# A change to a kernel

A Trainium2 kernel in Tile. Each change is traced through the code before it is run; then its result is given, and at the end why.

## The inputs

From the reference program:

~~~python
D_MODEL = 1024
BATCH = 1
SEQ = 2048
DEPTH = 1
DEC_BATCH = 1
DEC_SEQ = 512
PAST_LEN = 128
GRID_W = 64
D_MIX = D_MODEL
N_MIXERS = 4
GROUP_W = D_MIX // N_MIXERS
HEAD_DIM = 64
GROUP_HEADS = GROUP_W // HEAD_DIM
EPS = 1e-6
SGU_CHUNK = 128
DN_HEADS = GROUP_HEADS
DN_DK = HEAD_DIM
DN_DV = HEAD_DIM
DN_CHUNK = 64
CONV_K = 5
DN_CONV_CH = DN_HEADS * (2 * DN_DK + DN_DV)
ATT_HEADS = GROUP_HEADS
ATT_KV_HEADS = 2
ATT_QBLOCK = 128
ROPE_THETA = 10000.0
ROPE_AXIS_DIM = HEAD_DIM // 2
ROPE_FREQS = ROPE_AXIS_DIM // 2
POOL_WINDOWS = (2, 4, 8, 16)
POOL_GROUP = GROUP_W // len(POOL_WINDOWS)
IN_WIDTHS = (
    GROUP_W, GROUP_W, GROUP_W,
    DN_HEADS * DN_DK, DN_HEADS * DN_DK, DN_HEADS * DN_DV,
    DN_HEADS * DN_DV, 2 * DN_HEADS, 2 * DN_HEADS,
    ATT_HEADS * HEAD_DIM, ATT_KV_HEADS * HEAD_DIM,
    ATT_KV_HEADS * HEAD_DIM, ATT_HEADS * HEAD_DIM,
    GROUP_W, GROUP_W,
)
IN_COLS = sum(IN_WIDTHS)
kernel_name = "hybrid_parallel_group_encoder"
~~~

The reference program's inputs, by name, type and shape:

~~~text
x_prompt: float32 [1, 2048, 1024]
x_sample: float32 [1, 512, 1024]
norm_w: float32 [1, 1024]
w_in: float32 [1, 1024, 3088]
sgu_w: float32 [1, 4, 128, 128]
sgu_b: float32 [1, 4, 128]
conv_w: float32 [1, 5, 768]
a_log: float32 [1, 2, 4]
dt_bias: float32 [1, 2, 4]
dn_norm_w: float32 [1, 64]
q_norm_w: float32 [1, 64]
k_norm_w: float32 [1, 64]
pool_w: float32 [1, 4, 64, 64]
pool_scale: float32 [1, 256]
w_out: float32 [1, 1024, 1024]
~~~

## The kernel

This version passes the check below. Parts that the changes do not touch are left out, as marked.

~~~python
from contextlib import ExitStack
import concourse.bass as bass
import concourse.tile as tile
from concourse import mybir
from concourse._compat import with_exitstack
F32 = mybir.dt.float32
F16 = mybir.dt.float16
I32 = mybir.dt.int32
AF = mybir.ActivationFunctionType
ALU = mybir.AluOpType
AX = mybir.AxisListType
PSUM = bass.MemoryType.PSUM
DRAM = bass.MemoryType.DRAM
WS = 256.0
IWS = 1.0 / WS
MS = 1.0 / 16.0
EPS = 1e-6
KSC = 16.0
SSC = 8.0
DSC = 16.0
EARLY = 4
NAA = 5
LAG = 4
KBV = 1
E8 = 4
CVA = 0
REST = 28
PST = 1
LOWER = -2000000
NBB = 0
PAIR = ""
ZT = "tmp"
RT = "tmp"
MID = 3
URG = 4000000
MAGIC = float(0x5F3759DF)
PASS = (("C", "D", "E", "cz1", "cz0"), ("QA", "QB", "az0", "au0", "bz1"), ("dz1", "dz0", "bz0", "az1", "au1"))
class Trunk:
    BANKS = dict(A=("a0", "a1"), B=("b0", "b1"), C=("c",), CE=("c", "e"), D=("d0", "d1"), E=("e",),
                 S=("a0", "a1", "b1"), O=("b0",), M=("c", "d1", "d0"), X=("e",), P=("a0", "a1", "e"),
                 AA=("a0", "a1", "d0"), F=("a0", "a1"), NA=("a0", "a1"), B0=("b0", "b1", "c", "e"), S0=("a0", "a1"), M0=("c", "b1"), X0=("e",),
                 M2=("c", "d1"), X1=("e", "d0"), X2=("e", "d0", "a0", "a1", "b1", "c"), S2=("a0", "a1", "b1"))
    def __init__(self, tc, NP, NS, ins, outs):
        self.tc, self.nc = tc, tc.nc
        self.I, self.O = ins, outs
        self.turn, self.pools = {}, []
        self.NP, self.NS = NP, NS
        self.T = NP + NS
        self.NB, self.NT = self.T // 512, self.T // 128
        self.seqs = [(0, NP), (NP, NS)]
        self.first = {s // 512 for s, n in self.seqs}
        self.last = {(s + n) // 512 - 1 for s, n in self.seqs}
    def rsqrt_pool(self, pool, y, x, shape, tag):
        G, V = self.nc.gpsimd, self.nc.vector
        t = pool.tile(shape, F32, tag=tag + "_t", name=tag + "_t", bufs=2)
        V.tensor_scalar(y.bitcast(I32), x.bitcast(I32), -0.5, MAGIC, op0=ALU.mult, op1=ALU.add)
        for _ in range(3):
            G.tensor_tensor(t, y, y, op=ALU.mult)
            G.tensor_tensor(t, t, x, op=ALU.mult)
            G.tensor_scalar(t, t, -0.5, 1.5, op0=ALU.mult, op1=ALU.add)
            G.tensor_tensor(y, t, y, op=ALU.mult)
    def rsqrt(self, pool, y, x, shape, tag):
        V = self.nc.vector
        t = pool.tile(shape, F32, tag=tag + "_t", name=tag + "_t", bufs=2)
        V.tensor_scalar(y.bitcast(I32), x.bitcast(I32), -0.5, MAGIC, op0=ALU.mult, op1=ALU.add)
        for _ in range(3):
            V.tensor_tensor(t, y, y, op=ALU.mult)
            V.scalar_tensor_tensor(t, t, -0.5, x, op0=ALU.mult, op1=ALU.mult)
            last = V.scalar_tensor_tensor(y, t, 1.5, y, op0=ALU.add, op1=ALU.mult)
        return last.ins
    def pool(self, ctx, name, bufs=1, side="left"):
        p = ctx.enter_context(self.tc.tile_pool(name=name, bufs=bufs, side=side, reuse_waits="tile"))
        self.pools.append((name, p))
        return p
    def split3(self, parts, x, V=None):
        V = V or self.nc.vector
        for i, p in enumerate(parts):
            V.tensor_copy(p, x)
            if i < 2:
                V.tensor_tensor(x, x, p, op=ALU.subtract)
    def bank(self, tag, shape, name):
        g = self.BANKS[tag]
        self.turn[tag] = self.turn.get(tag, -1) + 1
        return self.ps.tile(shape, F32, tag=g[self.turn[tag] % len(g)], name=name, bufs=1)
    def split_w(self, pool, src, cols, tag, stage=None):
        nc = self.nc
        t = pool.tile([128, 2, 8, cols], F16, tag=tag, name=tag)
        for c in range(0, cols, 128):
            n = min(128, cols - c)
            w = self.stage() if stage is None else stage
            nc.sync.dma_start(w[:, :, :n], src[:, c:c + n].rearrange("(k p) c -> p k c", p=128))
            self.split_w_sb(t[:, :, :, c:c + n], w[:, :, :n])
        return t
    def stage(self):
        return self.st.tile([128, 8, 128], F32, tag="wst", name="wst")
    def split_w_sb(self, t, w):
        nc = self.nc
        nc.scalar.activation(t[:, 0], w, AF.Copy, scale=WS)
        nc.vector.scalar_tensor_tensor(t[:, 1], w, WS, t[:, 0], op0=ALU.mult, op1=ALU.subtract)
    def mm_fm(self, ps, w, x):
        *_, last = self.mm_parts(ps, w, x)
        return last
    def mm_parts(self, ps, w, x):
        for k in range(8):
            for i, (a, b) in enumerate(((0, 0), (1, 0), (0, 1))):
                xk = x[k][:, b, :] if isinstance(x, list) else x[:, b, k, :]
                mm = self.nc.tensor.matmul(ps, w[:, a, k, :], xk, start=k + i == 0, stop=k == 7 and i == 2)
            yield mm.ins
    def mm_fm2(self, ps, w, x, mid=None):
        for k in range(8):
            for p, v in zip(ps, w):
                for i, (a, b) in enumerate(((0, 0), (1, 0), (0, 1))):
                    mm = self.nc.tensor.matmul(p, v[:, a, k, :], x[k][:, b, :], start=k + i == 0, stop=k == 7 and i == 2)
            if mid and k == MID:
                mid(mm.ins)
        return mm.ins
    def consts(self, ctx):
        tc, nc, I = self.tc, self.nc, self.I
        self.cp = cp = self.pool(ctx, "const")
        self.nw = cp.tile([128, 8], F32, name="nw")
        self.ident = cp.tile([128, 128], F32, name="ident")
        self.ps = ctx.enter_context(tc.tile_pool(name="psum", bufs=1, space=PSUM))
        self.dram = ctx.enter_context(tc.tile_pool(name="dram", bufs=1, space=DRAM))
        NB, NT = self.NB, self.NT
        d = self.dram
        self.XS = [d.tile([128, 2, 8, 512], F16, name=f"xs{b}") for b in range(NB)]
        self.KX = [d.tile([4, 3, 64, 4, 2, 128], F16, name=f"kx{b}") for b in range(NB)]
        self.KV = [d.tile([4, 128, 512], F32, name=f"kv{b}") for b in range(NB)]
        self.MIX = [[d.tile([128, 2, 512], F16, name=f"mix{b}_{f}") for f in range(8)] for b in range(NB)]
        self.DG = [d.tile([128, 1024], F32, name=f"dg{b}") for b in range(NB)]
        self.XL = [d.tile([128, 1024], F32, name=f"xl{b}") for b in range(NB)]
        self.OD = [d.tile([128, 4, 256], F32, name=f"od{b}") for b in range(NB)]
        self.AT = [[d.tile([128, 2, 512], F16, name=f"at{t}_{i}") for i in range(2)] for t in range(NT)]
        self.SZ = [[d.tile([128, 512], F32, name=f"sz{b}_{f}") for f in range(4)] for b in range(NB)]
        self.QS = [d.tile([2, 4, 64, 512], F16, name=f"qs{b}") for b in range(NB)]
        self.KS = [d.tile([2, 2, 64, 512], F16, name=f"ks{b}") for b in range(NB)]
        self.TT = [[d.tile([128, 2, 512], F16, name=f"tt{t}_{i}") for i in range(2)] for t in range(NT)]
        self.DIF = [[d.tile([128, 512], F32, name=f"dif{b}_{f}") for f in range(2)] for b in range(NB)]
        self.MXD = [[d.tile([128, 512], F32, name=f"mxd{b}_{f}") for f in range(2)] for b in range(NB)]
        self.VT = [d.tile([128, 4, 260], F16, name=f"vt{b}") for b in range(NB)]
        self.LCJ = cp.tile([128, NT, 8], F32, name="lcj")
        self.C16 = cp.tile([128, NT, 3, 8], F16, name="c16")
        self.EG = [cp.tile([128, NT, 4], F32, name=f"eg{i}") for i in range(2)]
        self.NEG = [cp.tile([128, NT, 4], F32, name=f"neg{i}") for i in range(2)]
        self.KDS = [cp.tile([128, NT, 4], F32, name=f"kds{i}") for i in range(2)]
        self.EGT = cp.tile([128, NT, 8], F32, name="egt")
        self.RQK = cp.tile([128, NT, 8], F32, name="rqk")
    def load(self, name, shape, src=None, pool=None):
        t = (pool or self.cp).tile(shape, F32, tag=name, name=name)
        self.nc.sync.dma_start(t, self.I[name] if src is None else src)
        return t
    def late_consts(self, p):
        nc, I, cp = self.nc, self.I, self.cp
# ... lines 154 to 159 left out
        for i, n in enumerate(("negf", "negb")):
            t = cp.tile([128, 128], F16, tag=n + "h", name=n)
            nc.gpsimd.dma_start(t, I[n])
            self.neg.append(t)
        self.id16 = cp.tile([128, 128], F16, name="id16")
        nc.vector.tensor_copy(self.id16, self.ident)
        self.dnw = cp.tile([128, 1], F32, name="dnw")
# ... lines 167 to 169 left out
        self.sel = cp.tile([24, 8], F16, name="sel")
        nc.gpsimd.dma_start(self.sel, I["sel"])
    def phase1(self):
        tc, nc, I = self.tc, self.nc, self.I
        V, A, G, PE = nc.vector, nc.scalar, nc.gpsimd, nc.tensor
        NB = self.NB
        with ExitStack() as ctx:
            P = lambda n, b: self.pool(ctx, n, b, "right")
            xp, ho, sp, rp = P("x1", 5), P("h1o", 1), P("s1", 2), P("raw", 2)
            wp, he, ep, gp = P("w1", 1), P("h1e", 1), P("e1", 2), P("gt", 1)
            W, C = {}, {}
            def get_w(c, stage=None):
                if c not in W:
                    if c == "tm":
                        W[c] = self.split_w(wp, I["wtm"], 400, "wtm")
                    else:
                        W[c] = self.split_w(wp, I["wg1"][:, c * 128:(c + 1) * 128], 128, f"w1_{c}", stage)
                return W[c]
            def sgu_consts():
                C["w"] = sgu = gp.tile([128, 4, 128], F32, name="sgu")
                nc.sync.dma_start(sgu, I["sguT"])
                C["b"] = sgb = gp.tile([128, 2, 128], F32, name="sgb")
                for h in range(4):
                    nc.sync.dma_start(sgb[(h % 2) * 64:(h % 2) * 64 + 64, h // 2, :],
                                      I["sgu_b"][h:h + 1, :].to_broadcast([64, 128]))
            raws, sums = {}, {}
            def row_sums(b):
                ss = sums[b] = sp.tile([128, 4], F32, tag="ssx", name="ssx")
                for tt in range(4):
                    t0 = b * 512 + tt * 128
                    xm = sp.tile([128, 1024], F32, tag="xm", name="xm")
                    nc.sync.dma_start(xm, I["x"][t0:t0 + 128, :])
                    A.activation(xm, xm, AF.Square, accum_out=ss[:, tt:tt + 1])
            def load_x(b):
                xt = []
                def load_xt(k):
                    if b == 0 and k > 4:
                        xk = ep.tile([128, 512], F32, tag="cv", name="xt") if k < 7 else \
                            ep.tile([128, 512], F32, tag="sq", name="xt", bufs=1)
                    else:
                        xk = xp.tile([128, 512], F32, tag="xt", name="xt")
                    nc.sync.dma_start(xk, I["xT"][k * 128:(k + 1) * 128, b * 512:(b + 1) * 512])
                    xt.append(xk)
                if b == 0:
                    r0 = rp.tile([128, 6, 516], F32, tag="raw", name="sq0")
                    x0 = rp.tile([128, 6, 516], F32, tag="raw", name="sq1")
# ... lines 216 to 232 left out
                    ss = sp.tile([128, 4], F32, tag="ss0", name="ss0")
# ... lines 234 to 241 left out
                r = sp.tile([128, 4], F32, tag="rx", name="rx")
# ... lines 243 to 247 left out
                xs = (ho if b % 2 else he).tile([128, 2, 8, 512], F16, tag="xs", name="xs")
# ... lines 249 to 257 left out
            def conv(b):
# ... lines 259 to 261 left out
                for ct in range(6):
                    cv = ep.tile([128, 512], F32, tag="cv", name="cv")
# ... lines 264 to 270 left out
                    if ct < 4:
                        s, pair = 1 - ct // 2, ct % 2
                        dst = cv if s else ep.tile([128, 512], F32, tag=f"k{pair}", name="k", bufs=1)
# ... lines 274 to 276 left out
                        hl = ep.tile([128, 2, 512], F16, tag="hl", name="hl")
# ... lines 278 to 286 left out
                        sq = ep.tile([128, 512], F32, tag="sq", name="sq", bufs=1)
# ... lines 288 to 291 left out
                    else:
                        v = ep.tile([128, 512], F32, tag=f"v{ct}", name="v", bufs=1)
                        C["silu"] = A.activation(v, cv, AF.Silu).ins
                        vs.append(v)
                x8 = ep.tile([128, 4, 8], F32, tag="x8", name="x8")
                V.tensor_scalar(x8[:, :, 4:8], sq_ps, EPS, None, op0=ALU.add)
                kv = ep.tile([128, 4, 2, 4, 64], F32, tag="kv", name="kv", bufs=1)
                heads = lambda x: x.rearrange("p (a b) d -> p a b d", a=2)
                turned = lambda x: x.rearrange("p b a d -> p a b d")
                def turn(t2, parts):
                    tp = self.bank("B", [128, 2, 2, 2, 64], "tp")
                    for i in range(2):
                        for pr in range(2):
                            tt = 2 * t2 + i
                            PE.transpose(tp[:, i, pr].rearrange("p a d -> p (a d)"),
                                         parts[pr][:, tt * 128:(tt + 1) * 128], self.ident)
                    return tp
                for t2 in range(2):
                    tp = turn(t2, keys)
                    sq = ep.tile([128, 2, 4, 64], F32, tag="sq", name="sqk", bufs=1)
# ... lines 312 to 320 left out
                vsc = ep.tile([128, 4, 4], F32, tag="vsc", name="vsc")
# ... lines 322 to 330 left out
            def qkv(b, xs):
                raw = rp.tile([128, 6, 516], F32, tag="raw", name="raw")
# ... lines 333 to 346 left out
            def tmajor(b, xs):
                w = get_w("tm")
                av = ep.tile([128, 4, 256], F32, tag="av", name="av", bufs=1)
                vt = ep.tile([128, 4, 2, 130], F16, tag="vt", name="vt", bufs=1)
# ... lines 351 to 368 left out
                sq = sp.tile([128, 16, 64], F32, tag="xm", name="sqa")
                A.activation(sq.rearrange("p a d -> p (a d)"), av.rearrange("p a d -> p (a d)"), AF.Square)
                s4 = sp.tile([128, 16], F32, tag="s4", name="s4")
                V.tensor_reduce(s4, sq, axis=AX.X, op=ALU.add)
                V.tensor_scalar(s4, s4, 1.0 / 64.0, EPS, op0=ALU.mult, op1=ALU.add)
                r4 = ep.tile([128, 16], F32, tag="r4", name="r4")
# ... lines 375 to 378 left out
            def sgu_mix(b, av):
                for ft in range(2):
                    mx = self.bank("D", [128, 4, 128], "mx")
                    for tt in range(4):
                        for hh in range(2):
                            h = 2 * ft + hh
                            PE.matmul(mx[hh * 64:(hh + 1) * 64, tt, :], av[:, tt, h * 64:(h + 1) * 64],
                                      C["w"][:, h, :], start=True, stop=True)
                    t1 = ep.tile([128, 4, 128], F32, tag="sq", name="t1", bufs=1)
                    V.tensor_tensor(t1, mx, C["b"][:, ft:ft + 1, :].to_broadcast([128, 4, 128]), op=ALU.add)
                    nc.sync.dma_start(self.MXD[b][ft], t1.rearrange("p t i -> p (t i)"))
            self.BA = gp.tile([128, self.NT, 16], F32, name="ba")
            self.ones = gp.tile([128, 128], F32, name="ones")
# ... lines 392 to 394 left out
            early = ho.tile([128, 2, 8, 512], F16, tag="xs", name="early").bitcast(F32).rearrange(
# ... lines 396 to 416 left out
    def gates(self, p):
        tc, nc, I = self.tc, self.nc, self.I
        V, A, G, PE = nc.vector, nc.scalar, nc.gpsimd, nc.tensor
        n, ts = self.NT, slice(0, self.NT)
        sh = [128, n, 8]
        be, al = self.BA[:, ts, 0:8], self.BA[:, ts, 8:16]
        T = lambda name, shape: p.tile(shape, F32, tag=name, name=name)
        dt = T("dt", [128, 8])
        nc.sync.dma_start(dt, I["dt_bias"].rearrange("(o c) -> o c", o=1).to_broadcast([128, 8]))
        na = T("na", [128, 8])
        nc.sync.dma_start(na, I["a_log"].rearrange("(o c) -> o c", o=1).to_broadcast([128, 8]))
        A.activation(na, na, AF.Exp)
        b = T("b", sh)
        V.tensor_scalar(b, be, -80.0, -1.0, op0=ALU.max, op1=ALU.mult)
        A.activation(b, b, AF.Exp)
        V.tensor_scalar(b, b, 1.0, None, op0=ALU.add)
        V.reciprocal(b, b)
        xa, e, u, l = (T(name, sh) for name in ("xa", "e", "u", "l"))
        bc = lambda t: t.unsqueeze(1).to_broadcast(sh)
        V.tensor_tensor(xa, al, bc(dt), op=ALU.add)
        V.scalar_tensor_tensor(e, xa, -1.0, xa, op0=ALU.mult, op1=ALU.min)
        A.activation(e, e, AF.Exp)
        V.tensor_scalar(u, e, 1.0, None, op0=ALU.add)
        A.activation(l, u, AF.Ln)
        V.scalar_tensor_tensor(u, u, -1.0, e, op0=ALU.add, op1=ALU.subtract)
        V.tensor_tensor(l, l, u, op=ALU.subtract)
        V.scalar_tensor_tensor(l, xa, 0.0, l, op0=ALU.max, op1=ALU.add)
        g = l
        V.scalar_tensor_tensor(g, l, -1.0, bc(na), op0=ALU.mult, op1=ALU.mult)
        rk = self.RQK[:, ts, 0:4]
        rk2 = T("rk2", [128, n, 4])
        V.tensor_tensor(rk2, rk, rk, op=ALU.mult)
        lams = b
        V.tensor_tensor(lams.rearrange("p t (i h) -> p t i h", i=2), b.rearrange("p t (i h) -> p t i h", i=2),
                        rk2.unsqueeze(2).to_broadcast([128, n, 2, 4]), op=ALU.mult)
        lcj = self.LCJ[:, ts]
        V.tensor_scalar(lcj, lams, 1e-37, None, op0=ALU.max)
        ln = A.activation(lcj, lcj, AF.Ln).ins
        with tc.issue_after(ln):
            for i in range(2):
                lam = lams[:, :, i * 4:i * 4 + 4]
                for m, dst in ((self.mg[i], self.EG[i]), (self.lg[i], self.KDS[i])):
                    q = self.bank("D", [128, n, 4], "gq")
                    PE.matmul(q, m, g[:, :, i * 4:i * 4 + 4], start=True, stop=True)
                    A.activation(dst[:, ts], q, AF.Exp)
                q = self.bank("D", [128, n, 4], "gc")
                PE.matmul(q, self.mc[i], g[:, :, i * 4:i * 4 + 4], start=True, stop=True)
                V.tensor_tensor(lcj[:, :, i * 4:i * 4 + 4], lcj[:, :, i * 4:i * 4 + 4], q, op=ALU.subtract)
                c = T("c", [128, n, 4])
                V.tensor_copy(c, q)
                self.split3([self.C16[:, ts, k, i * 4:i * 4 + 4] for k in range(3)], c)
                V.tensor_scalar(self.EG[i][:, ts], self.EG[i][:, ts], 1.0 / (KSC * SSC), None, op0=ALU.mult)
                V.tensor_scalar(self.NEG[i][:, ts], self.EG[i][:, ts], -1.0, None, op0=ALU.mult)
                V.scalar_tensor_tensor(self.KDS[i][:, ts], self.KDS[i][:, ts], DSC, lam, op0=ALU.mult, op1=ALU.mult)
            q = self.bank("D", [128, n, 8], "gtot")
            PE.matmul(q.rearrange("p t c -> p (t c)"), self.ones, g.rearrange("p t c -> p (t c)"), start=True, stop=True)
            A.activation(self.EGT[:, ts], q, AF.Exp)
    SRC = ("bz0", "bz1", "QA", "QB", "C", "D", "cz0", "cz1", "dz0", "dz1", "au0", "au1", "az0", "az1")
    def fold(self):
        nc, I, G, PE, A = self.nc, self.I, self.nc.gpsimd, self.nc.tensor, self.nc.scalar
        self.late = []
        self.W2, self.folded, self.nw2 = {}, {}, 0
        bd = self.wp.tile([128, 2, 128], F32, name="bd")
        G.memset(bd, 0.0)
        for g in range(4):
            r = slice((g % 2) * 64, (g % 2) * 64 + 64)
            nc.sync.dma_start(bd[r, g // 2, r], I["pool_w"][g])
        self.bd = bd
    def weights(self, *names):
        nc, I, PE, A = self.nc, self.I, self.nc.tensor, self.nc.scalar
# ... lines 487 to 493 left out
        for n in names:
            self.W2[n] = self.wp.tile([128, 2, 8, 128], F16, tag=f"w2_{self.nw2 % 5}", name="w2")
# ... lines 496 to 512 left out
    def phase2(self, names, ep, shared, stop=None):
        tc, nc, I = self.tc, self.nc, self.I
        V, A, G, PE = nc.vector, nc.scalar, nc.gpsimd, nc.tensor
        NB, W = self.NB, self.W2
        if "qw" not in vars(self):
            wp = self.wp
            self.qw = qw = wp.tile([128, 4], F32, name="qw")
# ... lines 520 to 522 left out
            self.pedge = wp.tile([128, 2, 2, 8], F32, name="pedge")
            nc.sync.dma_start(self.pedge, I["pedge"])
            self.pinv = wp.tile([128, 2], F32, name="pinv")
            nc.sync.dma_start(self.pinv, I["pinv"])
            self.rexp, self.blk = [], wp.tile([128, 8], F32, name="blk")
            nc.sync.dma_start(self.blk, I["blk"])
            for h in (4, 2):
                self.rexp.append(wp.tile([3 * h, 128], F16, name=f"rexp{h}"))
                nc.gpsimd.dma_start(self.rexp[-1], I[f"rexp{h}"])
            self.psc = wp.tile([128, 2], F32, name="psc")
            nc.sync.dma_start(self.psc, I["pool_scale"].rearrange("(f p) -> p f", p=128))
        qw, pedge, pinv, rexp, blk = self.qw, self.pedge, self.pinv, self.rexp, self.blk
        def tmp(name, tag):
            return ep.tile([128, 528], F32, tag=tag, name=name, bufs=2)
        def tmp512(name, tag="tmp"):
            return tmp(name, tag)[:, 0:512]
        pools = {}, {}
        def parts(acc, n, xs):
            for ins in self.mm_parts(acc, W[n], xs):
                yield
            later(ins)
        def gate(n, xs, dst, tags, acc=None):
            if acc is None:
                acc = self.bank(tags, [128, 512], "accz")
                yield from parts(acc, n, xs)
            A.activation(dst, acc, AF.Tanh, scale=0.5 * IWS)
            V.scalar_tensor_tensor(dst, dst, 1.0, acc, op0=ALU.add, op1=ALU.mult)
        def norm_sums(sq, h):
            sb = self.bank("NA", [128, 512], "ssp")
            for tt in range(4):
                PE.matmul(sb[:, tt * h:tt * h + h], sq[:, tt * 128:tt * 128 + 128], blk[:, 0:4] if h == 4 else blk[:, 4:6],
                          start=True, stop=True)
            s = ep.tile([128, 4, h], F32, tag=f"s{h}", name="s")
            V.tensor_scalar(s.rearrange("p t h -> p (t h)"), sb[:, 0:4 * h], 1.0 / 64.0, EPS, op0=ALU.mult, op1=ALU.add)
            r = ep.tile([128, 4, h], F32, tag=f"r{h}", name="r")
            self.rsqrt_pool(ep, r, s, [128, 4, h], f"r{h}")
            r16 = ep.tile([128, 4, 3, h], F16, tag=f"r16{h}", name="r16")
            self.split3([r16[:, :, i, :] for i in range(3)], r, G)
            return r16
        def norm_turn(r16, h):
            sb = self.bank("NA", [128, 512], "turned")
            for tt in range(4):
                PE.matmul(sb[0:3 * h, tt * 128:tt * 128 + 128], r16[:, tt].rearrange("p i h -> p (i h)"), self.id16,
                          start=True, stop=True)
            rt = ep.tile([12, 512], F16, tag="rt16", name="rt16", bufs=1)
            A.activation(rt[0:3 * h], sb[0:3 * h, :], AF.Copy)
            return rt
        def norm_spread(rt, h):
            rb = self.bank("NA", [128, 512], "rb")
            PE.matmul(rb, rexp[0 if h == 4 else 1], rt[0:3 * h], start=True, stop=True)
            return rb
        def pool_block(b, f):
            x = pools[f].pop(b)
            lo, hi, every = slice(0, 64), slice(64, 128), slice(0, 128)
            def add(o, i, r, a, c, w):
                n, j = 512 + 2 * w, 8 - w
                G.tensor_tensor(o[r, j:j + n], i[r, j - a:j - a + n], i[r, j + c:j + c + n], op=ALU.add)
            sg, sh = tmp("sg", "pw"), tmp("sh", "pw")
            if f == 0:
                add(sg, x, every, 1, 0, 1)
                add(sh, sg, hi, 1, 1, 0)
            else:
                add(sg, x, every, 1, 0, 7)
                add(sh, sg, every, 1, 1, 6)
                add(sg, sh, every, 2, 2, 4)
                add(sh, sg, hi, 4, 4, 0)
            for r, y in ((lo, sg), (hi, sh)):
                if b in self.first:
                    G.tensor_tensor(y[r, 8:16], y[r, 8:16], pedge[r, f, 0, :], op=ALU.mult)
                if b in self.last:
                    G.tensor_tensor(y[r, 512:520], y[r, 512:520], pedge[r, f, 1, :], op=ALU.mult)
                V.scalar_tensor_tensor(sg[r, 8:520], y[r, 8:520], pinv[r, f:f + 1], x[r, 8:520],
                                       op0=ALU.mult, op1=ALU.subtract)
            nc.sync.dma_start(self.DIF[b][f], sg[:, 8:520])
        def new_raw(b, f):
            raw = pools[f][b] = ep.tile([128, 528], F32, tag=f"raw{f}", name="rawp")
            return raw
        def pool_ready(b, f):
            raw = pools[f][b]
            if b in self.first:
                G.memset(raw[:, 0:8], 0.0)
            else:
                before = pools[f][b - 1]
                G.tensor_copy(raw[:, 0:8], before[:, 512:520])
                G.tensor_copy(before[:, 520:528], raw[:, 8:16])
                pool_block(b - 1, f)
            if b in self.last:
                G.memset(raw[:, 520:528], 0.0)
                pool_block(b, f)
        def store_qk(dst, s):
            if s.shape[2] == 2:
                for half in range(2):
                    for hl in range(2):
                        nc.sync.dma_start(dst[hl, :, half * 32:half * 32 + 32, :], s[:, hl, half, :])
            else:
                for half in range(2):
                    for hl in range(2):
                        nc.sync.dma_start(dst[hl, :, half * 32:half * 32 + 32, :], s[half * 64:half * 64 + 64, hl, 0, :])
        def rope_q(a, c, cs):
            t = [tmp512("rt", RT) for _ in range(2)]
            V.tensor_tensor(t[0], a, cs[:, 1], op=ALU.mult)
            V.tensor_tensor(t[1], c, cs[:, 1], op=ALU.mult)
            V.tensor_tensor(a, a, cs[:, 0], op=ALU.mult)
            V.tensor_tensor(c, c, cs[:, 0], op=ALU.mult)
            V.tensor_tensor(a, a, t[1], op=ALU.subtract)
            V.tensor_tensor(c, c, t[0], op=ALU.add)
        def finish_q(b, q, rt):
            s = ep.tile([128, 2, 2, 512], F16, tag="qk16", name="q16", bufs=1)
            with urgent():
                rb = norm_spread(rt, 4)
                for i in range(2):
                    V.tensor_tensor(q[i], q[i], rb, op=ALU.mult)
            for i in range(2):
                A.activation(s[:, 0, i], q[i], AF.Copy)
                V.tensor_tensor(s[:, 1, i], q[i], s[:, 0, i], op=ALU.subtract)
            store_qk(self.QS[b], s)
        def rope_k(kt, ks, cs):
            V.scalar_tensor_tensor(kt, kt, qw[:, 2:3], cs[:, 0], op0=ALU.mult, op1=ALU.mult)
            V.scalar_tensor_tensor(ks, ks, qw[:, 3:4], cs[:, 1], op0=ALU.mult, op1=ALU.mult)
            G.tensor_tensor(kt, kt, ks, op=ALU.add)
        def finish_k(b, kt, rt):
            s = ep.tile([128, 2, 2, 512], F16, tag="qk16", name="k16", bufs=1)[:, :, 0:1]
            with urgent():
                rb = norm_spread(rt, 2)
                V.tensor_tensor(kt, kt, rb, op=ALU.mult)
            A.activation(s[:, 0, 0], kt, AF.Copy)
            G.tensor_tensor(s[:, 1, 0], kt, s[:, 0, 0], op=ALU.subtract)
            store_qk(self.KS[b], s)
        def later(ins):
            if late:
                with tc.issue_after(ins):
                    late.pop(0)()
        urgent = lambda: tc.high_priority(offset=URG)
        late = self.late
        def load_xs(b):
            xs = []
            for k in range(8):
                x = self.xp.tile([128, 2, 512], F16, tag="xs2", name="xs2", bufs=8)
                nc.sync.dma_start(x, self.XS[b][:, :, k, :])
                xs.append(x)
            return xs
        def gates(b, xs=None):
            tags = tags_of(b)
            xs = xs or load_xs(b)
            for n in names:
                if n[0] in "bc":
                    z = tmp512("zz", ZT)
                    yield from gate(n, xs, z, tags)
                    nc.sync.dma_start(self.SZ[b]["bc".index(n[0]) * 2 + int(n[2])], z)
                    continue
                if n[:2] not in ("az", "dz"):
                    continue
                ft = int(n[2])
                ld = tmp512("ld")
                nc.sync.dma_start(ld, (self.MXD if n[0] == "a" else self.DIF)[b][ft])
                z = tmp512("gz", "pw")
                yield from gate(n, xs, z, tags)
                if n[0] == "a":
                    acc = self.bank(tags, [128, 512], "accu")
                    yield from parts(acc, f"au{ft}", xs)
                    V.tensor_tensor(ld, ld, acc, op=ALU.mult)
                    G.tensor_tensor(ld, ld, z, op=ALU.mult)
                    self.store_mix(ep, b, ft, ld, 2.0 ** -17, shared)
                else:
                    V.scalar_tensor_tensor(z, ld, self.psc[:, ft:ft + 1], z, op0=ALU.mult, op1=ALU.mult)
                    self.store_mix(ep, b, 6 + ft, z, 2.0 ** -9, shared)
        def tags_of(b):
            if not shared:
                return ("A", "A", "X0", "X0", "X0")[b]
            return "AA" if names is PASS[0] and b < NAA else "A"
        def chain(sq, h, finish):
            st = {}
            def first():
                with urgent():
                    st["r"] = norm_sums(sq, h)
            def turn():
                with urgent():
                    st["r"] = norm_turn(st["r"], h)
            late.extend([first, turn, lambda: finish(st["r"])])
        for b in range(NB if stop is None else stop):
# ... lines 703 to 709 left out
            def col(n):
                acc = self.bank(tags, [128, 512], "accq")
                return acc, self.mm_fm(acc, W[n], xs)
            if "QA" in names or "C" in names:
                t0 = b * 512 - (0 if b * 512 < self.NP else self.NP)
                cs = ep.tile([128, 2, 512], F32, tag="cs", name="cs", bufs=1)
                nc.sync.dma_start(cs, I["rope"][:, :, t0:t0 + 512])
            if "QA" in names:
                q = [ep.tile([128, 512], F32, tag=f"q{i}", name="q", bufs=1) for i in range(2)]
                sqs = []
                for i, n in enumerate(("QA", "QB")):
                    acc, mm = col(n)
                    sqs.append(tmp512("sq"))
                    A.activation(sqs[i], acc, AF.Square, scale=IWS)
                    A.activation(q[i], acc, AF.Copy, scale=qw[:, i:i + 1])
                    later(mm)
                G.tensor_tensor(sqs[0], sqs[0], sqs[1], op=ALU.add)
                rope_q(q[0], q[1], cs)
                chain(sqs[0], 4, lambda r, a=(b, q): finish_q(*a, r))
            if "E" in names:
                acc, mm = col("E")
                raw = new_raw(b, 1)
                A.activation(raw[:, 8:520], acc, AF.Copy, scale=IWS)
                later(mm)
                pool_ready(b, 1)
            if "C" in names:
                kt, ks = [ep.tile([128, 512], F32, tag=f"k{i}", name="k", bufs=1) for i in range(2)]
                raw = new_raw(b, 0)
                ac, ad = (self.bank(tags, [128, 512], "accq") for _ in range(2))
                mm = self.mm_fm2((ac, ad), (W["C"], W["D"]), xs, later)
                A.activation(kt[lo], ac[lo], AF.Copy, scale=IWS)
                A.activation(ks[hi], ac[lo], AF.Copy, scale=IWS)
                A.activation(raw[lo, 8:520], ac[hi], AF.Copy, scale=IWS)
                A.activation(kt[hi], ad[lo], AF.Copy, scale=IWS)
                A.activation(ks[lo], ad[lo], AF.Copy, scale=IWS)
                A.activation(raw[hi, 8:520], ad[hi], AF.Copy, scale=IWS)
                sqk = tmp512("sqk")
                A.activation(sqk, kt, AF.Square)
                rope_k(kt, ks, cs)
                later(mm)
                chain(sqk, 2, lambda r, a=(b, kt): finish_k(*a, r))
                pool_ready(b, 0)
            for _ in gates(b, xs):
                pass
        while late and names is not PASS[0]:
            late.pop(0)()
        return gates
    def phase3(self, kp, ap, wp, ep, e5, rest, post):
        tc, nc, I = self.tc, self.nc, self.I
        V, A, G, PE, NB = nc.vector, nc.scalar, nc.gpsimd, nc.tensor, self.NB
        if True:
            wo = []
            for k in range(8):
                t = wp.tile([128, 2, 1024], F16, name=f"wo{k}")
                w = self.stage().rearrange("p a b -> p (a b)")
                nc.sync.dma_start(w, I["w_out"][k * 128:k * 128 + 128, :])
                A.activation(t[:, 0], w, AF.Copy, scale=WS)
                V.scalar_tensor_tensor(t[:, 1], w, WS, t[:, 0], op0=ALU.mult, op1=ALU.subtract)
                wo.append(t)
            def w0(b):
                return "0" if b == 0 else "2" if b == self.NB - 1 else ""
            def load_q(b, h):
                qa = ap.tile([128, 512], F16, tag="qa", name="qa")
                qb = ap.tile([65, 512], F16, tag="qb", name="qb")
                for i in range(2):
                    nc.sync.dma_start(qa[i * 64:i * 64 + 64, :], self.QS[b][0, h])
                nc.sync.dma_start(qb[0:64, :], self.QS[b][1, h])
                return qa, qb
            def row_max(seq, b, h):
# ... lines 779 to 782 left out
                mm = ap.tile([128, 4, nsc], F32, tag="mm", name="mm")
# ... lines 784 to 790 left out
                m16 = ap.tile([128, 4], F16, tag="m16", name="m16")
# ... lines 792 to 798 left out
            def attn(seq, b, h, nxt):
                s0, n, KA, KB, vt = seq
                nst, kv = n // 128, h // 2
                if h == 0:
                    ocs[b] = ap.tile([128, 4, 4, 64], F32, tag="oc", name="oc")
                oc = ocs[b]
                qa, qb = qs.pop((b, h))
                O = self.bank("O", [128, 4, 65], "O")
                for st in range(nst):
# ... lines 808 to 811 left out
                    e = ap.tile([128, 512], F32, tag="e", name="e", bufs=4)
                    A.activation(e, sp, AF.Exp)
                    next(nxt, None)
                    p = ap.tile([128, 2, 512], F16, tag="p", name="p", bufs=6)
# ... lines 816 to 824 left out
                rd = ap.tile([128, 4, 1], F32, tag="rd", name="rd")
# ... lines 826 to 831 left out
                for f in range(2):
                    sz = ap.tile([128, 512], F32, tag="sz3", name="sz3", bufs=1)
# ... lines 834 to 840 left out
            def outproj(b):
                mix = []
                for f in range(8):
                    p, tag, n = (pool5(), "mx5", 7) if b % 2 and f < 7 else (ep, "mx4", 1) if b % 2 else (ep, "mx3", 8)
                    m = p.tile([128, 2, 512], F16, tag=tag, name="mx3", bufs=n)
                    nc.sync.dma_start(m, self.MIX[b][f])
                    mix.append(m)
                def units():
                    for tt in range(4):
                        t0 = b * 512 + tt * 128
                        xr = ep.tile([128, 1024], F32, tag="xr", name="xr")
                        nc.sync.dma_start(xr, I["x"][t0:t0 + 128, :])
                        y = ep.tile([128, 1024], F32, tag="y", name="y")
# ... lines 854 to 870 left out
            def pool5():
                if not p5:
                    p5.append(e5())
                return p5[0]
            def pump(ins):
                clock[0] += 1
                n = 1
                with tc.high_priority(offset=LOWER), tc.issue_after(ins):
                    while n and queue and queue[0][0] <= clock[0]:
                        if next(queue[0][1], 0) == 0:
                            queue.pop(0)
                        else:
                            n -= 1
            def load_kv(s0, n):
                KA, KB = [], []
                vt = kp.tile([128, n // 512, 4, 2, 130], F16, tag=f"vt{s0}", name="vt3")
                for b in range(n // 512):
                    nc.sync.dma_start(vt[:, b].rearrange("p t k d -> p t (k d)"), self.VT[s0 // 512 + b])
                for kv in range(2):
                    ka = kp.tile([128, n], F16, tag=f"ka{s0}{kv}", name="ka")
                    kb = kp.tile([65, n], F16, tag=f"kb{s0}{kv}", name="kb")
# ... lines 892 to 950 left out
                def rest():
                    for b in range(self.NB - PST, self.NB):
                        yield from gates(b)
                    c2.close()
                self.phase3(kp, ap, wp, e3, lambda: self.pool(c1, "e5"), rest(), lambda b: post(po, b))
    def front(self, dp, dq):
        nc = self.nc
        V, A, G, PE = nc.vector, nc.scalar, nc.gpsimd, nc.tensor
        TTs = [dp.tile([128, 8, 128], F32, name=f"tt{d}") for d in range(2)]
        Tns = [dp.tile([128, 8, 64], F32, name=f"tn{d}") for d in range(2)]
        for x in TTs + Tns:
            G.memset(x, 0.0)
        done, st = [], {}
        def pre(t):
            grp = "B" if done else "B0"
            kx, ky = [dq.tile([128, 4, 2, 128], F16, tag=f"kx{i}", name="kx", bufs=2) for i in range(2)]
# ... lines 967 to 969 left out
            if t % 4 == 0:
# ... lines 971 to 974 left out
                st["ct"] = dq.tile([24, 512], F16, tag="ct", name="ct", bufs=1)
# ... lines 976 to 978 left out
            for d in range(2):
# ... lines 980 to 982 left out
                dt = dq.tile([128, 4, 128], F32, tag="dt", name="dt", bufs=3)
# ... lines 984 to 989 left out
            for d in range(2):
                nls.append(dp.tile([128, 4, 128], F32, tag="nl", name="nl", bufs=8 + 2 * EARLY))
# ... lines 992 to 1003 left out
            for d in range(2):
                nl = nls[d]
                dg = dq.tile([128, 4, 32], F32, tag="dg", name="dg", bufs=2)
# ... lines 1007 to 1014 left out
                at = dq.tile([128, 2, 512], F16, tag="at16", name="at16", bufs=2)
# ... lines 1016 to 1019 left out
        def lanes(tds):
            L = len(tds) * 16
            b = tds[0][0] // 4
            done.append(b)
            nf = dp.tile([128, 1056], F32, tag="lnl", name="lnl", bufs=1)
            xf = dp.tile([128, 1056], F32, tag="lx", name="lx", bufs=1)
# ... lines 1026 to 1032 left out
            def dot(out, x, y, shape):
                tmp = dp.tile([128, 1024], F32, tag="ltmp", name="ltmp", bufs=1)
                n = shape[1] * shape[2] * shape[3]
                t = tmp[:, 0:n].rearrange("p (a b c) -> p a b c", a=shape[1], b=shape[2])
                V.tensor_tensor(t, x.to_broadcast(shape), y.to_broadcast(shape), op=ALU.mult)
                V.tensor_reduce(out, t, axis=AX.X, op=ALU.add)
# ... lines 1039 to 1047 left out
        def levels(t):
            nls = [[st.pop((t + j, d)) for j in range(2)] for d in range(2)]
            at = lambda d, j, rows, cols: nls[d][j // 4][rows, j % 4, cols]
            both = range(2)
            tnds = []
            for d in both:
                TT, Tn = TTs[d], Tns[d]
                d32 = dp.tile([128, 8, 32], F32, tag=f"d32{d}", name="d32", bufs=1)
# ... lines 1056 to 1059 left out
                if d == 0:
                    tnd = dp.tile([128, 8, 32], F32, tag="tnd", name="tnd", bufs=1)
# ... lines 1062 to 1070 left out
                for j in range(2):
                    B = 2 * d + j
# ... lines 1073 to 1081 left out
            z1 = dp.tile([128, 8, 64], F32, tag="z", name="z1", bufs=2)[:, :, 0:32]
            for u in range(8):
                for d, H, pr, sr in halves:
                    PE.matmul(z1p[sr, u, :], at(d, u, pr, sr), tnds[d][pr, u, :], start=True, stop=True,
                              tile_position=(pr.start, sr.start))
            A.activation(z1, z1p, AF.Copy)
            t1p = self.bank("CE", [128, 8, 32], "t1p")
            tnp = self.bank("CE", [128, 8, 32], "tnp")
            for u in range(8):
                for d, H, pr, sr in halves:
                    PE.matmul(t1p[pr, u, :], z1[sr, u, :], TTs[d][sr, u, sr], start=True, stop=True,
                              tile_position=(sr.start, pr.start))
                for d, H, pr, sr in halves:
                    if H == d:
                        PE.matmul(tnp[sr, u, :], TTs[d][sr, u, sr], z1[sr, u, :], start=True, stop=True,
                                  tile_position=(sr.start, sr.start))
            for d, H, pr, sr in halves:
# ... lines 1099 to 1105 left out
            z2 = dp.tile([128, 8, 64], F32, tag="z", name="z2", bufs=2)
            for u in range(8):
                for d, Pr, Sr in ends:
                    PE.matmul(z2p[Sr, u, :], at(d, u, Pr, Sr), Tns[d][Pr, u, :], start=True, stop=True,
                              tile_position=(Pr.start, Sr.start))
            A.activation(z2, z2p, AF.Copy)
            t2p = self.bank("CE", [128, 8, 64], "t2p")
            for u in range(8):
                for d, Pr, Sr in ends:
                    PE.matmul(t2p[Pr, u, :], z2[Sr, u, :], TTs[d][Sr, u, Sr], start=True, stop=True,
                              tile_position=(Sr.start, Pr.start))
            for d, Pr, Sr in ends:
                TT = TTs[d]
                A.activation(TT[Pr, :, Sr], t2p[Pr], AF.Copy)
                t16 = dp.tile([128, 2, 8, 128], F16, tag="tt16", name="tt16", bufs=1)
# ... lines 1121 to 1125 left out
    def recurrence(self, dp):
        nc = self.nc
        V, A, G, PE = nc.vector, nc.scalar, nc.gpsimd, nc.tensor
        S = {}
        done = {}
        def rec(t, d, seq):
            b, tt = t // 4, t % 4
            kx = dp.tile([128, 4, 2, 128], F16, tag="kx3", name="kx3", bufs=2)
            nc.sync.dma_start(kx.rearrange("p h s f -> p (h s f)"),
                              self.KX[b][tt, 0:2].rearrange("p d h s f -> (p d) (h s f)"))
            kv = dp.tile([128, 2, 4, 64], F32, tag="kv2", name="kv2", bufs=2)
            nc.sync.dma_start(kv.rearrange("p s h d -> p (s h d)"), self.KV[b][tt])
            at, TT = [dp.tile([128, 2, 4, 128], F16, tag=n, name=n, bufs=2) for n in ("at2", "tt2")]
# ... lines 1139 to 1141 left out
            k16 = dp.tile([128, 2, 4, 2, 64], F16, tag="kd16", name="kd16", bufs=2)
# ... lines 1143 to 1147 left out
            up = self.bank("D", [128, 512], "up")
            ks = up.rearrange("p (q h d) -> p q h d", q=2, h=4)
            o = dp.tile([128, 4, 64], F32, tag="o", name="o", bufs=3)
            PAIRS = ((0, 0), (0, 1), (1, 0))
            each = lambda x: x.unsqueeze(2).to_broadcast([128, 4, 64])
            if s is None:
                S[seq, d] = dp.tile([128, 4, 64], F32, tag=f"S{seq}{d}", name="S", bufs=1)
            if s is not None:
                s16 = dp.tile([128, 2, 4, 64], F16, tag=f"s16{d}", name="s16", bufs=1)
                A.activation(s16[:, 0], s, AF.Copy, scale=SSC)
                V.scalar_tensor_tensor(s16[:, 1], s, SSC, s16[:, 0], op0=ALU.mult, op1=ALU.subtract)
                for q in range(2):
                    for h in range(4):
                        for i in range(2):
                            PE.matmul(ks[:, q, h, :], kx[:, h, q, :], s16[:, i, h, :], start=i == 0, stop=i == 1)
                V.tensor_tensor(o, ks[:, 0], each(self.NEG[d][:, t, :]), op=ALU.mult)
                V.tensor_tensor(kv[:, 1], o, kv[:, 1], op=ALU.add)
                V.tensor_tensor(o, ks[:, 1], each(self.EG[d][:, t, :]), op=ALU.mult)
                G.tensor_tensor(s, s, each(self.EGT[:, t, d * 4:d * 4 + 4]), op=ALU.mult)
            r = kv[:, 1]
            r16, v16 = [dp.tile([128, 2, 4, 64], F16, tag=n, name=n, bufs=2) for n in ("r16", "v16")]
            A.activation(r16[:, 0], r, AF.Copy, scale=DSC)
            V.scalar_tensor_tensor(r16[:, 1], r, DSC, r16[:, 0], op0=ALU.mult, op1=ALU.subtract)
            av, su = ks[:, 0], ks[:, 1]
            for h in range(4):
                for n, (a, c) in enumerate(PAIRS):
# ... lines 1174 to 1191 left out
            if second:
                ol = dp.tile([128, 4, 64], F32, tag="ol", name="ol", bufs=1)
# ... lines 1194 to 1198 left out
        def post(dp, b):
            ob = dp.tile([128, 4, 4, 64], F32, tag="ob", name="ob", bufs=1)
            nc.sync.dma_start(ob.rearrange("p t h d -> p t (h d)"), self.OD[b])
            m = dp.tile([128, 4, 4], F32, tag="om", name="om", bufs=2)
            for i in range(2):
                sq = dp.tile([128, 8, 64], F32, tag="szb", name="osq", bufs=1)
# ... lines 1205 to 1210 left out
            s = dp.tile([128, 4, 4], F32, tag="os", name="os", bufs=2)
# ... lines 1212 to 1215 left out
            for f in range(2):
                sz = dp.tile([128, 512], F32, tag="szb", name="szb", bufs=1)
# ... lines 1218 to 1228 left out
        step, post = self.recurrence(rp)
# ... lines 1230 to 1260 left out
    def store_mix(self, pool, b, f, y, scale, shared=False):
        nc = self.nc
        if shared:
            m = pool.tile([128, 2, 2, 512], F16, tag="qk16", name="mixs", bufs=1)[:, 0]
        else:
            m = pool.tile([128, 2, 512], F16, tag="mixs", name="mixs", bufs=1)
        nc.scalar.activation(m[:, 0], y, AF.Copy, scale=scale * MS)
        nc.vector.scalar_tensor_tensor(m[:, 1], y, scale * MS, m[:, 0], op0=ALU.mult, op1=ALU.subtract)
        nc.sync.dma_start(self.MIX[b][f], m)
def host_arrays(np, inp):
    g = {k: np.asarray(v) for k, v in inp.items()}
    xp, xs = g["x_prompt"][0], g["x_sample"][0]
    NP, NS = xp.shape[0], xs.shape[0]
# ... lines 1274 to 1310 left out
    k0, k1 = (wcol(kn, i)[:64] for i in range(2))
# ... lines 1312 to 1323 left out
    out["rexp4"] = np.tile(blk[:, 0:4].T, (3, 1))
    out["rexp2"] = np.tile(blk[:, 4:6].T, (3, 1))
    out["sel"] = np.tile(np.eye(8, dtype=f4), (3, 1))
# ... lines 1327 to 1330 left out
    ang = np.tile(ang.reshape(32, n), (4, 1))
# ... lines 1332 to 1334 left out
def kernel(**inputs):
# ... lines 1336 to 1342 left out
    ins = {k: nc.dram_tensor("in_" + k, a.shape, _mybir.dt.from_np(a.dtype), kind="ExternalInput").ap()
           for k, a in arrays.items()}
    outs = [nc.dram_tensor(n, (s, 1024), F32, kind="ExternalOutput").ap() for n, s in (("y_prompt", NP), ("y_sample", NS))]
# ... lines 1346 to 1350 left out
~~~

## The check

Each version is built for the chip and then run in the instruction-level simulator with its race detector on. The run must end, and the outputs must be finite and agree with the reference within bounds. A version can fail by a data race, a semaphore race, a deadlock, NaN or inf, wrong values, a read of memory that it has not written, or a refusal by the build. The simulator fills memory that was never written with NaN and refuses most reads of bytes that still belong to an earlier tile. Tile gives a tile its slot at its first write; tiles of one tag take their slots in the order in which the code first writes them, while other ready work may be reordered; a deadlock over slots is found when the kernel is built.

## Change 1, to the kernel above

~~~diff
--- before.py
+++ after.py
@@ -553,7 +553,8 @@
                 PE.matmul(sb[:, tt * h:tt * h + h], sq[:, tt * 128:tt * 128 + 128], blk[:, 0:4] if h == 4 else blk[:, 4:6],
                           start=True, stop=True)
             s = ep.tile([128, 4, h], F32, tag=f"s{h}", name="s")
-            V.tensor_scalar(s.rearrange("p t h -> p (t h)"), sb[:, 0:4 * h], 1.0 / 64.0, EPS, op0=ALU.mult, op1=ALU.add)
+            A.activation(s.rearrange("p t h -> p (t h)"), sb[:, 0:4 * h], AF.Copy, scale=1.0 / 64.0)
+            G.tensor_scalar(s, s, EPS, None, op0=ALU.add)
             r = ep.tile([128, 4, h], F32, tag=f"r{h}", name="r")
             self.rsqrt_pool(ep, r, s, [128, 4, h], f"r{h}")
             r16 = ep.tile([128, 4, 3, h], F16, tag=f"r16{h}", name="r16")
@@ -570,7 +571,9 @@
         def norm_spread(rt, h):
             rb = self.bank("NA", [128, 512], "rb")
             PE.matmul(rb, rexp[0 if h == 4 else 1], rt[0:3 * h], start=True, stop=True)
-            return rb
+            rs = tmp512("rs", RT)
+            A.activation(rs, rb, AF.Copy)
+            return rs
         def pool_block(b, f):
             x = pools[f].pop(b)
             lo, hi, every = slice(0, 64), slice(64, 128), slice(0, 128)
@@ -650,8 +653,9 @@
             store_qk(self.KS[b], s)
         def later(ins):
             if late:
+                step = late.pop(0)
                 with tc.issue_after(ins):
-                    late.pop(0)()
+                    step and step()
         urgent = lambda: tc.high_priority(offset=URG)
         late = self.late
         def load_xs(b):
@@ -698,7 +702,7 @@
             def turn():
                 with urgent():
                     st["r"] = norm_turn(st["r"], h)
-            late.extend([first, turn, lambda: finish(st["r"])])
+            late.extend([first, None, turn, lambda: finish(st["r"])])
         for b in range(NB if stop is None else stop):
             if not shared:
                 for _ in gates(b):
@@ -752,7 +756,8 @@
             for _ in gates(b, xs):
                 pass
         while late and names is not PASS[0]:
-            late.pop(0)()
+            step = late.pop(0)
+            step and step()
         return gates
     def phase3(self, kp, ap, wp, ep, e5, rest, post):
         tc, nc, I = self.tc, self.nc, self.I
~~~

### Trace

**Step 1. The hunks in order.**
- `norm_sums`: the Vector scale-and-add on `sb` becomes an ACT Copy with `scale=1/64` into `s`, then a Pool add of `EPS` on `s`. Bank group "NA" (a0, a1), tag `s{h}`.
- `norm_spread`: `rb` (PSUM, "NA") is copied by ACT into a new `rs = tmp512("rs", RT)`, tag "tmp", bufs=2. `rs` is returned.
- `later`: pops a step, which may be `None`, then calls it.
- `chain`: the list grows from three entries to four: first, None, turn, finish.
- The drain loop accepts `None`.

**Step 2. norm_sums.** ACT may read PSUM, and `sb[:, 0:4*h]` is written by the matmuls for tt 0..3, 4*h columns in all. `s` is SBUF, so Pool may add to it; the Trainium skill forbids Pool only on PSUM. The value is sum/64 + EPS as before. Pool then feeds `rsqrt_pool`, whose first operation is on Vector; these are tile dependencies on `s`, which Tile orders with semaphores. Closed by `G.tensor_scalar(s, s, EPS, None, op0=ALU.add)` touching only `s`.

**Step 3. norm_spread operands.** `rs` is [128, 512] F32 in SBUF, fully written by the ACT copy before Vector reads it in `finish_q` or `finish_k`. Tag "tmp" already has this shape, so no space is added. Vector now reads two SBUF inputs, both starting at partition 0. Legal and initialised; its slot is left for step 7.

**Step 4. None handling.** `step and step()` skips `None`, and `if late` protects the pop. No crash. The effect is on where steps run: each chain now takes four calls of `later`, with finish one call further on. Where does finish land?

**Step 5. Calls of later in PASS[0], ("C","D","E","cz1","cz0").** Per block, in code order:
1. after E's `mm_fm`;
2. inside `mm_fm2`, as `mid`, at k == MID = 3;
3. after the copies and `rope_k`;
4. cz1, at the end of `parts`;
5. cz0.

`chain(sqk, 2, ...)` is called after call 3. In block 0, calls 1 to 3 find nothing queued by the printed lines. Call 4 runs first and call 5 runs None (formerly turn). In block 1, call 1 runs turn (formerly finish), and call 2 runs `finish_k(0, kt, rt)`. So finish moved from the end of E into the middle of the joint C/D accumulation. The same holds for blocks 2, 3 and 4, as five calls per block cover four entries.

**Step 6. Which banks are open at that point?** The order in the code is `ac, ad = (self.bank(tags, ...) for _ in range(2))`, then matmuls k=0..3 into both, then `mid`, then k=4..7, then the copies. Both tiles have therefore been first written and are not yet released when `norm_spread` asks for `self.bank("NA", ...)`.

The lengths 2048 and 512 give five blocks, in line with the five-entry tuple in `tags_of`. With NAA = 5, every PASS[0] block uses "AA" = (a0, a1, d0). A block takes five turns: E, ac, ad, cz1, cz0. If "AA" starts at turn 0, block 1 has E at 5 (d0), ac at 6 (a0), ad at 7 (a1). Block 2 has ac at 11 (d0), ad at 12 (a0); block 3 has ac at 16 (a1), ad at 17 (d0).

"NA" is (a0, a1). Block 0's chain takes turns 0, 1, 2, so `rb` at 2 is a0 if it starts at 0. In block 1 both a0 and a1 are held by ac and ad, so `rb` conflicts whichever parity "NA" begins with. Should unseen lines offset "AA", the residues still run through all three over blocks 1 to 3, so some block holds both a0 and a1.

**Step 7. Can rb get its bank?** Each bank tag has bufs=1, and tiles of one tag are first written in code order, so `rb` must wait until ac (or ad) is released. Release needs all readers, including `A.activation(kt[lo], ac[lo], AF.Copy, scale=IWS)` and, for ad, `A.activation(kt[hi], ad[lo], ...)`.

The new `kt` has tag k0 with bufs=1: `ep.tile([128, 512], F32, tag=f"k{i}", name="k", bufs=1)`. Its first write needs the previous block's `kt` released. That old `kt` is still used by `finish_k`: `V.tensor_tensor(kt, kt, rb, op=ALU.mult)`, then the ACT copy and Pool subtract into `s`. The multiply needs `rs`, and `rs` needs `rb`.

The circle is `rb` matmul → release of ac in a0 → copy into the new `kt` → release of the old `kt` → multiply → `rs` → `rb` matmul. If `rb` were a1, ad replaces ac; its copy writes the same `kt` tile, which also needs the slot.

Do `urgent()` or reordering break this? Priority chooses among ready instructions, and none of these can become ready. The "tmp" slot for `rs` is not needed for the circle.

**Step 8. Was it open before?** Formerly finish ran at call 1 of the next block. Only E's accumulator preceded it there, and its reader writes `raw[:, 8:520]`, which does not wait on the old `kt`. Then ac and ad came after `rb` in code order. The added entry is what closes the circle.

**Step 9. PASS[1].** Finish for q moves to QA of the next block, after the new `q[0]` (tag q0, bufs=1) is written in code from a bank of "A" = (a0, a1), with `rb` again in a0 or a1. Equal banks would give a similar circle; the starting turn of "A" depends on omitted lines, so this remains possible only.

**Step 10. Weighing.** The arithmetic and operand rules hold. The circle of step 7 exists on every schedule in PASS[0], as early as block 1 when "AA" starts at turn 0. Slot cycles are found while building, before any value could be wrong. The forecast is a deadlock over the PSUM bank slot and the `kt` slot.

Verdict before the run: it deadlocks (chance of passing: 4 in 100).

### Result

The version deadlocked.

~~~text
DeadlockException: Deadlock detected!
Tile wst_11080 (needed by I-11081, InstDMACopy from kernel.py::511) is waiting for a slot of tag 'wst' (without tag= or offset=, a tile's tag is its name) of pool 'wst' (bufs=2); all of that tag's slots are held by wst_11070, wst_11075.
Tile w2_11069 (needed by I-11072, InstActivation from kernel.py::98) is waiting for a slot of tag 'w2_0' of pool 'w2' (bufs=1); all of that tag's slots are held by w2_1433.
Tile w2_11074 (needed by I-11077, InstActivation from kernel.py::98) is waiting for a slot of tag 'w2_1' of pool 'w2' (bufs=1); all of that tag's slots are held by w2_1452.
Tile kx3_5656 (needed by I-5657, InstDMACopy from kernel.py::1139) is waiting for a slot of tag 'kx3' (without tag= or offset=, a tile's tag is its name) of pool 'dr' (bufs=2); all of that tag's slots are held by kx3_5492, kx3_5574.
Tile kv2_5658 (needed by I-5659, InstDMACopy from kernel.py::1142) is waiting for a slot of tag 'kv2' (without tag= or offset=, a tile's tag is its name) of pool 'dr' (bufs=2); all of that tag's slots are held by kv2_5494, kv2_5576.
Tile xs2_3754 (needed by I-3755, InstDMACopy from kernel.py::665) is waiting for a slot of tag 'xs2' (without tag= or offset=, a tile's tag is its name) of pool 'x2' (bufs=8); all of that tag's slots are held by xs2_3515, xs2_3517, xs2_3519, xs2_3521, xs2_3523, xs2_3525, xs2_3527, xs2_3529.
Tile cs_3770 (needed by I-3771, InstDMACopy from kernel.py::720) is waiting for a slot of tag 'cs' (without tag= or offset=, a tile's tag is its name) of pool 'e2' (bufs=1); all of that tag's slots are held by cs_3531.
Tile rb_3610 (needed by I-3611, InstMatmult from kernel.py::573) is waiting for a slot of tag 'a0' of pool 'psum' (bufs=1); all of that tag's slots are held by accq_3583.
Tile k_3580 (needed by I-3645, InstActivation from kernel.py::744) is waiting for a slot of tag 'k0' of pool 'e2' (bufs=1); all of that tag's slots are held by k_3363.
[cut]
~~~

## Trying a fix

Step 7 found it: rb_3610 waits for a0 under accq_3583, while k_3580 waits for k0 under k_3363. Queue each chain one call earlier, keeping the gap but restoring finish's call; cover step 9's q chain, and keep `rs` off bz1's "tmp" order. The message is cut.

~~~diff
--- before.py
+++ after.py
@@ -572,5 +572,5 @@
             rb = self.bank("NA", [128, 512], "rb")
             PE.matmul(rb, rexp[0 if h == 4 else 1], rt[0:3 * h], start=True, stop=True)
-            rs = tmp512("rs", RT)
+            rs = tmp512("rs", "pw")
             A.activation(rs, rb, AF.Copy)
             return rs
@@ -727,8 +727,10 @@
                     A.activation(sqs[i], acc, AF.Square, scale=IWS)
                     A.activation(q[i], acc, AF.Copy, scale=qw[:, i:i + 1])
-                    later(mm)
+                    if i == 0:
+                        later(mm)
                 G.tensor_tensor(sqs[0], sqs[0], sqs[1], op=ALU.add)
                 rope_q(q[0], q[1], cs)
                 chain(sqs[0], 4, lambda r, a=(b, q): finish_q(*a, r))
+                later(mm)
             if "E" in names:
                 acc, mm = col("E")
@@ -751,6 +753,6 @@
                 A.activation(sqk, kt, AF.Square)
                 rope_k(kt, ks, cs)
+                chain(sqk, 2, lambda r, a=(b, kt): finish_k(*a, r))
                 later(mm)
-                chain(sqk, 2, lambda r, a=(b, kt): finish_k(*a, r))
                 pool_ready(b, 0)
             for _ in gates(b, xs):
~~~

Finish_k returns to E's call and finish_q to bz1's, before new `kt` or `q` writes. At bz1, `rs` under "tmp" would precede `zz`, whose write frees a bank `rb` may need; "pw" avoids that and is already used in both passes with two slots. First now runs one call earlier, after its inputs and all readers of the accumulators. Omitted pool sizes and queued calls are the remaining risk, so passing is likely. Chance of passing: 84 in 100.

The patched version passed the check.

The run confirms that the four edits together pass; none was tested alone, and the patched version was not run on a chip. The patch cures the fault and keeps the gap, giving up one call between the matmuls and the norm sums. "Finish_k returns to E's call" is false for block 4: PASS[0] skips the drain, so that finish waits for a later pass, likely PASS[1]'s QA call. A second `k0` slot would break the circle of step 7; it would leave the q chain of step 9 as change 1 made it.

## Why change 1 failed

The rule that decides, stated with the check, is that tiles of one tag are first written in code order, and each bank tag has bufs=1: `rb` comes after the accumulator that holds its bank, `ac` (or `ad`), so it waits for that one's readers. Before the change the three-entry list protected the same `bufs=1` lines, because `finish_k` ran at the next block's E call, where `rb` preceded `ac`, `ad` and the new `kt`.

On a chip. The build stops while the instructions are being ordered, so no program exists and nothing reaches a chip.

The trace in hindsight. The forecast was right, and steps 5 to 7 decided it. The message agrees with them on bank `a0` and tag `k0`; it does not name the block, so "block 1" stays likely.

Step 6's five blocks are inferred from the printed lengths and the five-entry tuple, and its starting turn allows for unseen lines. Step 9's circle on `q0` was not seen in a run and rests on omitted lines. In the patched version `finish_q` runs at bz1's call, before the next block's `q` is written, so that circle is absent there.

To carry over. When a deferred step is pushed to a later call site, list the tiles already written but not yet released there. Check whether their readers need a slot of a tag whose slots are all held until the deferred step has run, while that step needs a slot that those tiles hold.
